# A change to a kernel

A Trainium2 kernel in Tile. Each change is traced through the code before it is run; then its result is given, and at the end why.

## The inputs

From the reference program:

~~~python
D_MODEL = 1024
BATCH = 1
SEQ = 256
DEPTH = 1
CHUNK = 64
QBLOCK = 128
SB_HEADS = 8
SB_HEAD_DIM = 64
SB_WIDTH = SB_HEADS * SB_HEAD_DIM
HG_HEADS = 8
HG_KDIM = 64
HG_VDIM = 64
HG_WIDTH = HG_HEADS * HG_KDIM
HG_VWIDTH = HG_HEADS * HG_VDIM
N_BRANCHES = 2
N_GROUPS = 4
EXPERTS_PER_GROUP = 4
N_EXPERTS = N_GROUPS * EXPERTS_PER_GROUP
TOP_K_INNER = 2
D_EXPERT = 512
IN_COLS = 3 * SB_WIDTH + 2 * HG_WIDTH + 2 * HG_VWIDTH + N_BRANCHES * D_MODEL
EPS = 1e-6
kernel_name = 'hybrid_stickbreak_hgrn2_hmoe'
_drawn_inputs = setup_inputs
def setup_inputs(seed: int = 0) -> dict:
    key = jax.random.key(seed)
    ks = jax.random.split(key, 17)
    f32 = jnp.float32
    def nrm(k, shape, scale):
        return jax.random.normal(k, shape, f32) * scale
    return {
        'x': nrm(ks[0], (BATCH, SEQ, D_MODEL), 1.0),
        'ln1_g': 1.0 + nrm(ks[1], (DEPTH, D_MODEL), 0.02),
        'w_in': nrm(ks[2], (DEPTH, D_MODEL, IN_COLS), D_MODEL ** -0.5),
        'w_branch_sb': nrm(ks[3], (DEPTH, SB_WIDTH, D_MODEL), SB_WIDTH ** -0.5),
        'w_branch_hg': nrm(ks[4], (DEPTH, HG_VWIDTH, D_MODEL), HG_VWIDTH ** -0.5),
        'hg_norm_g': 1.0 + nrm(ks[5], (DEPTH, HG_VWIDTH), 0.02),
        'hg_lb_logits': nrm(ks[6], (DEPTH + 1, HG_WIDTH), 0.1),
        'w_out': nrm(ks[7], (DEPTH, D_MODEL, D_MODEL), D_MODEL ** -0.5),
        'ln2_g': 1.0 + nrm(ks[8], (DEPTH, D_MODEL), 0.02),
        'w_router_group': nrm(ks[9], (DEPTH, D_MODEL, N_GROUPS), D_MODEL ** -0.5),
        'b_router_group': nrm(ks[10], (DEPTH, N_GROUPS), 0.01),
        'w_router_expert': nrm(ks[11], (DEPTH, D_MODEL, N_EXPERTS), D_MODEL ** -0.5),
        'b_router_expert': nrm(ks[12], (DEPTH, N_EXPERTS), 0.01),
        'w_exp_gate': nrm(ks[13], (DEPTH, N_EXPERTS, D_MODEL, D_EXPERT), D_MODEL ** -0.5),
        'w_exp_up': nrm(ks[14], (DEPTH, N_EXPERTS, D_MODEL, D_EXPERT), D_MODEL ** -0.5),
        'w_exp_down': nrm(ks[15], (DEPTH, N_EXPERTS, D_EXPERT, D_MODEL), D_EXPERT ** -0.5),
        'final_g': 1.0 + nrm(ks[16], (D_MODEL,), 0.02),
    }
def setup_inputs(seed=0):
    import zlib
    import numpy as np
    out = dict(_drawn_inputs(seed))
    spreads = {}
    factors = {'hg_norm_g': 5.07,
     'hg_lb_logits': 3.515,
     'ln2_g': 3.441,
     'b_router_group': 5.835,
     'b_router_expert': 6.584,
     'final_g': 2.864}
    for name, (base, spread) in spreads.items():
        noise = np.random.default_rng([zlib.crc32(name.encode()), seed]).standard_normal(out[name].shape)
        drawn = base * np.exp(spread * noise) if base else spread * noise
        out[name] = __import__('jax').numpy.asarray(drawn.astype(out[name].dtype))
    for name, factor in factors.items():
        out[name] = (out[name] * factor).astype(out[name].dtype)
    return out
~~~

## The kernel

This version passes the check below. Parts that the changes do not touch are left out, as marked.

~~~python
import contextlib
from contextlib import ExitStack
import concourse.bass as bass
import concourse.tile as tile
from concourse import mybir
from concourse.masks import make_identity
from concourse._compat import with_exitstack
F32 = mybir.dt.float32
F32R = mybir.dt.float32r
BF16 = mybir.dt.bfloat16
I32 = mybir.dt.int32
AF = mybir.ActivationFunctionType
ALU = mybir.AluOpType
AX = mybir.AxisListType
PSUM = bass.MemoryType.PSUM
P = 128
NTOK = 256
D = 1024
KT = D // P
NE = 16
DE = 512
CAP = 64
EPS = 1e-6
THRESH = CAP
@with_exitstack
def hybrid_kernel(ctx: ExitStack, tc: tile.TileContext, x, ln1_g, w_in, w_bsb, w_bhg, hg_norm_g,
                  hg_lb, w_out, ln2_g, w_rg, b_rg, w_re, b_re, w_gate, w_up, w_down, final_g, out):
    nc = tc.nc
    cp = ctx.enter_context(tc.tile_pool(name="cp", bufs=1))
    bp = ctx.enter_context(tc.tile_pool(name="bp", bufs=1, reuse_waits="tile"))
    ps = ctx.enter_context(tc.tile_pool(name="ps", bufs=1, space=PSUM, reuse_waits="tile"))
    x, ln1_g, w_in, w_bsb, w_bhg = x[0], ln1_g[0], w_in[0], w_bsb[0], w_bhg[0]
    hg_norm_g, w_out, ln2_g = hg_norm_g[0], w_out[0], ln2_g[0]
    w_rg, b_rg, w_re, b_re = w_rg[0], b_rg[0], w_re[0], b_re[0]
    w_gate, w_up, w_down = w_gate[0], w_up[0], w_down[0]
# ... lines 36 to 38 left out
    def nosync(ins, after):
        tc.add_manual_dep(ins, after.name, mybir.DependencyInfo(
            mybir.DependencyClass.NoSync, mybir.DependencyReason.DATA), reason="table order")
    def act_set(name):
        ld = nc.scalar.preload_act_table_set(name).ins
        for i in special + barrier:
            nosync(ld, i)
        special.clear()
        barrier[:] = [ld]
    def act(out_, in_, func, **kw):
        i = nc.scalar.activation(out_, in_, func, **kw)
        if func in (AF.Exp, AF.Ln, AF.Sigmoid, AF.Silu):
            for b in barrier:
                nosync(i.ins, b)
            special.append(i.ins)
        return i
    EXPLN, SIGM, SILU = "natural_log_exp_and_others", "sigmoid_and_others", "silu_and_others"
    ctx.enter_context(tc.manual_schedule(engines={mybir.EngineType.PE}))
    def blk(tag, shape, dt=F32, name=None):
        return bp.tile([P] + list(shape), dt, name=name or tag, tag=tag)
    x2 = blk("x", [2, D], name="x2")
    xv = x.rearrange("(t p) d -> p t d", p=P)
    for c0 in (0, 512):
        nc.sync.dma_start(x2[:, :, c0:c0 + 512], xv[:, :, c0:c0 + 512])
    rowt = blk("w0", [6, P], name="rowt")
    rowa, rows = rowt[0:8, 0], rowt[0:20, 1]
    nc.scalar.dma_start(rowa, ln1_g.rearrange("(k p) -> k p", p=P))
    act_set(EXPLN)
    nc.scalar.dma_start(rows[0:8], hg_lb.rearrange("r (k p) -> (r k) p", p=P))
    nc.scalar.dma_start(rows[8:12], hg_norm_g.rearrange("(k p) -> k p", p=P))
    nc.scalar.dma_start(rows[12:20], ln2_g.rearrange("(k p) -> k p", p=P))
    row4 = rowt[:, 2:6].rearrange("p a b -> p (a b)")
    nc.scalar.dma_start(row4[0:2], ln2_g.rearrange("(k c) -> k c", c=512))
    ident = cp.tile([P, P], F32, name="ident")
    make_identity(nc, ident)
    epst = cp.tile([P, 1], F32, name="epst")
    nc.vector.memset(epst, EPS)
    LV = [1, 2, 4, 8, 16, 32, 64]
# ... lines 77 to 79 left out
    tro = cp.tile([P, 2, P], F32R, name="tro")
# ... lines 81 to 85 left out
    for c0 in (0, 256):
# ... lines 87 to 98 left out
    def level_masks(after):
        nosync(nc.gpsimd.memset(lmask, 1.0).ins, after)
        for i, B in enumerate(LV):
            mv = lmask[:, i].rearrange("p (n b) -> p n b", b=B)
            n = 64 // B
            nc.gpsimd.affine_select(mv, mv, [[-2 * B, n], [0, B]], ALU.is_ge, 0.0, base=0,
                                    channel_multiplier=1)
            nc.gpsimd.affine_select(mv, mv, [[2 * B, n], [0, B]], ALU.is_ge, 0.0, base=B - 1,
                                    channel_multiplier=-1)
    iota1 = cp.tile([P, CAP], F32, name="iota1")
    nc.gpsimd.iota(iota1, [[1, CAP]], base=512, channel_multiplier=0,
                   allow_small_or_imprecise_dtypes=True)
    trib = cp.tile([P, P], BF16, name="trib")
    nc.gpsimd.memset(trib, 1.0)
    nc.gpsimd.affine_select(trib, trib, [[1, P]], ALU.is_ge, 0.0, base=0, channel_multiplier=-1)
    nc.gpsimd.affine_select(trib, trib, [[-1, P]], ALU.not_equal, 512.0, base=0, channel_multiplier=1)
    oneb = cp.tile([P, P], BF16, name="oneb")
    nc.vector.memset(oneb, 1.0)
    ltri = cp.tile([P, 4, 4], F32, name="ltri")
    nc.gpsimd.memset(ltri, 1.0)
    nc.gpsimd.affine_select(ltri, ltri, [[1, 4], [-1, 4]], ALU.is_gt, 0.0, base=0, channel_multiplier=0)
    def warm(n, tag):
        pw = ps.tile([P, P], F32, name="warm%d" % warm.n, tag=tag)
        warm.n += 1
        for i in range(n):
            nc.tensor.matmul(pw, ident, ident, start=True, stop=True)
    warm.n = 0
    warm(5, "A1")
    pts = [ps.tile([P, 2, NTOK], F32, name="pt%d" % k2, tag=["B0", "B1", "C0", "C1"][k2]) for k2 in range(4)]
    def x_tr(k):
        for t in range(2):
            nc.tensor.transpose(pts[k // 2][:, k % 2, t * P:(t + 1) * P], x2[:, t, k * P:(k + 1) * P], ident)
    g1c = cp.tile([P, 8], F32, name="g1c")
    cols = cp.tile([P, 28], F32, name="cols")
    pcol = ps.tile([P, 32], F32, name="pcol", tag="D0")
    nc.tensor.transpose(pcol[:, 0:8], rowa, ident[:8, :8])
    marks = {"g1c": nc.vector.tensor_copy(g1c, pcol[:, 0:8]).ins}
    warm(2, "A1")
    for k in range(KT):
        x_tr(k)
    def rms_scale(dst, ss, n, nm):
        v = cp.tile(list(ss.shape), F32, name="v_" + nm)
        y = cp.tile(list(ss.shape), F32, name="y_" + nm)
        act(y, ss, AF.Ln, bias=epst, scale=1.0 / n)
        marks["half"] = nc.vector.tensor_scalar(v, ss, -0.5 / n, -0.5 * EPS, ALU.mult, ALU.add).ins
        marks["exp"] = act(y, y, AF.Exp, scale=-0.5).ins
        nc.vector.tensor_scalar(v, y, y, v, ALU.mult, ALU.mult)
        nc.vector.tensor_scalar(dst, v, 1.5, y, ALU.add, ALU.mult)
    ring = ["r%d" % i for i in range(3)]
    state = {"n": 0, "tags": list(ring)}
    def load(src, shape, tag=None, parts=1):
        tags = state["tags"]
        load.n += 1
        if tag is None:
            tag = tags[state["n"] % len(tags)]
            state["n"] += 1
        w = blk(tag, shape, name="wt%d" % load.n)
        if parts == 1:
            nc.sync.dma_start(w, src)
        return w
    load.n = 0
    def split(raw, shape, k, pieces=1, pool=()):
        split.n += 1
        h = blk("sh%d" % (split.n % 2), shape, F32R, name="h%s" % k)
        l = blk("sl%d" % (split.n % 2), shape, F32R, name="l%s" % k)
        n = shape[0] // pieces
        for i in range(pieces):
            sl = slice(i * n, i * n + n)
            marks["split"] = act(h[:, sl], raw[:, sl], AF.Copy).ins
            low = (nc.gpsimd if i in pool else nc.vector).tensor_sub(l[:, sl], raw[:, sl], h[:, sl].bitcast(F32))
        marks["low"] = low.ins
        return h, l
    split.n = 0
    def mm3(dst, pairs):
        n = len(pairs)
        for i, ((ah, al), (bh, bl)) in enumerate(pairs):
            nc.tensor.matmul(dst, ah, bh, start=i == 0, stop=False)
            nc.tensor.matmul(dst, ah, bl, start=False, stop=False)
            nc.tensor.matmul(dst, al, bh, start=False, stop=i == n - 1)
    wv = w_in.rearrange("(k p) c -> p k c", p=P)
    COLS = [8, 9, 6, 7, 12, 13, 0, 2, 1, 3]
    WIDE = [4, 10, 14, 16, 18, 20]
    NCH = len(COLS)
    NUN = NCH + 2 * len(WIDE)
    chunks = {}
    def pre(n):
        if NCH <= n < NUN:
            c, kh = WIDE[(n - NCH) // 2], (n - NCH) % 2
            raw = load(wv[:, 4 * kh:4 * kh + 4, c * 256:c * 256 + 512], [4, 512])
            chunks[n] = split(raw, [4, 512], "p%d_%d" % (c, kh), pieces=2)
        elif n < NCH:
            c = COLS[n]
            raw = load(wv[:, :, c * 256:(c + 1) * 256], [KT, 256], parts=2 if n == 1 else 1)
            for k in (0, 4) if n == 1 else ():
                nc.sync.dma_start(raw[:, k:k + 4], wv[:, k:k + 4, c * 256:(c + 1) * 256])
            chunks[n] = split(raw, [KT, 256], "p%d" % c, pieces=2)
    hTH = blk("tH", [KT, NTOK], F32R, "hTH")
    hTL = blk("tL", [KT, NTOK], F32R, "hTL")
    xn = blk("m0", [2, D], name="xn")
    ss1 = cp.tile([P, 2], F32, name="ss1")
    ssp = cp.tile([P, 2, 2], F32, name="ssp")
    fac = cst[:, 1344:1600]
    def first():
        raw = load(None, [KT, 256], parts=4)
        c = COLS[0] * 256
        h = blk("sh1", [KT, 256], F32R, name="hfirst")
        l = blk("sl1", [KT, 256], F32R, name="lfirst")
        for i in range(4):
            nc.sync.dma_start(raw[:, 2 * i:2 * i + 2], wv[:, 2 * i:2 * i + 2, c:c + 256])
        prev = {}
        def then(key, i):
            if key in prev:
                nosync(i.ins, prev[key])
            prev[key] = i.ins
            return i.ins
        def gh(k):
            marks["hT"] = then("act", act(hTH[:, k], pts[k // 2][:, k % 2], AF.Copy, scale=g1c[:, k:k + 1]))
        def gl(k):
            marks["hL"] = then("dve", nc.vector.scalar_tensor_tensor(
                hTL[:, k], pts[k // 2][:, k % 2], g1c[:, k:k + 1], hTH[:, k].bitcast(F32), ALU.mult, ALU.subtract))
        def wh(i):
            sl = slice(2 * i, 2 * i + 2)
            if i < 1:
                then("dve", nc.vector.tensor_copy(h[:, sl], raw[:, sl]))
            else:
                marks["split"] = then("act", act(h[:, sl], raw[:, sl], AF.Copy))
        def wl(i):
            sl = slice(2 * i, 2 * i + 2)
            eng, key = (nc.vector, "dve") if i == 2 else (nc.gpsimd, "pool")
            return then(key, eng.tensor_sub(l[:, sl], raw[:, sl], h[:, sl].bitcast(F32)))
        def sq(t, c0):
            y, s = x2[:, t, c0:c0 + 512], ssp[:, c0 // 512, t:t + 1]
            if t:
                then("dve", nc.vector.scalar_tensor_tensor(xn[:, t, c0:c0 + 512], y, 1.0, y, ALU.mult, ALU.mult,
                                                           accum_out=s))
            else:
                then("act", act(xn[:, t, c0:c0 + 512], y, AF.Square, accum_out=s))
        prev["dve"] = marks["g1c"]
        sq(0, 0)
        sq(1, 0)
        for k in range(6):
            gh(k)
            if k < 2:
                gl(k)
            if k == 0:
                wh(0)
            if k == 4:
                wh(1)
        wl(0)
        wl(1)
        wh(2)
        gh(6)
        gh(7)
        wh(3)
        for k in range(2, KT):
            gl(k)
        marks["low"] = wl(3)
        wl(2)
        sq(0, 512)
        sq(1, 512)
        marks["hT"], marks["wl"] = prev["act"], prev["dve"]
        level_masks(marks["low"])
        chunks[0] = h, l
        split.n = 1
    first()
    def factors():
        with tc.issue_after(marks["hT"]), tc.issue_after(marks["wl"]), tc.high_priority():
            nc.vector.tensor_add(ss1, ssp[:, 0], ssp[:, 1])
            for t in range(2):
                rms_scale(ss1[:, t:t + 1], ss1[:, t:t + 1], D, "n1%d" % t)
            for t in range(2):
                marks["dg"] = nc.vector.tensor_scalar(xn[:, 0, t * P:t * P + P], ident, ss1[:, t:t + 1], -1.0,
                                                      ALU.mult, ALU.mult).ins
    def spread():
        pf = ps.tile([P, NTOK], F32, name="pf", tag="D1")
        for t in range(2):
            nc.tensor.matmul(pf[:, t * P:t * P + P], negone, xn[:, 0, t * P:t * P + P], start=True, stop=True)
        nc.vector.tensor_copy(fac, pf)
    factors()
    facb = fac[:, None, :].to_broadcast([P, 2, NTOK])
    gsb = blk("gs", [2, D], name="gsb")
    ghg = blk("gh", [2, D], name="ghg")
    qkT = blk("m0", [2, 4, NTOK], name="qkT")
    vv = blk("m1", [2, 2, 512], name="vv")
    QZ = blk("m2", [4, 2, NTOK], name="QZ")
# ... lines 284 to 287 left out
    qk0 = esg[:, 0]
    with tc.issue_after(marks["low"]):
        nc.gpsimd.memset(QZ, 0.0)
    qs = blk("m5", [4, NTOK], name="qs")
    ngc, g2c = cols[:, 8:12], cols[:, 12:20]
    g2p = cols[:, 20:28].rearrange("p (r k) -> p k r", k=2)
    lb = cp.tile([P, 4], F32, name="lb")
    oml = cp.tile([P, 4], F32, name="oml")
    def vectors():
        pcol = ps.tile([P, 32], F32, name="pcol2", tag="D0")
        nc.tensor.transpose(pcol[:, 0:20], rows, ident[:20, :20])
        for r in range(4):
            nc.tensor.transpose(pcol[:, 20 + 2 * r:22 + 2 * r], row4[0:2, r::4], ident[:2, :2])
        nc.vector.tensor_copy(cols, pcol[:, 0:28])
        lbm = cp.tile([P, 4], F32, name="lbm")
        nc.vector.tensor_max(lbm, cols[:, 0:4], cols[:, 4:8])
        lbe = cp.tile([P, 2, 4], F32, name="lbe")
# ... lines 305 to 309 left out
        nc.vector.tensor_mul(lb, lbe[:, 0], lbm)
        nc.vector.tensor_scalar(oml, lb, -1.0, 1.0, ALU.mult, ALU.add)
        nc.vector.tensor_scalar_mul(ngc, ngc, -0.5)
    pps = {}
    def wide(n, t):
        g, kh = (n - NCH) // 2, (n - NCH) % 2
        wh, wl = chunks[n]
        if kh == 0:
            pps[g, t] = ps.tile([P, 512], F32, name="pv%d_%d" % (g, t), tag="A%d" % t)
        pp = pps[g, t]
        sl = slice(t * P, (t + 1) * P)
        for k in range(4):
            hh, hl = hTH[:, 4 * kh + k, sl], hTL[:, 4 * kh + k, sl]
            nc.tensor.matmul(pp, hh, wh[:, k], start=kh == k == 0, stop=False)
            nc.tensor.matmul(pp, hh, wl[:, k], start=False, stop=False)
            nc.tensor.matmul(pp, hl, wh[:, k], start=False, stop=kh == 1 and k == 3)
        return pp
    def half(n, m):
        wh, wl = chunks[n]
        if m == 0:
            pps[n] = ps.tile([P, 2, 256], F32, name="pp%d" % n, tag="%s%d" % ("B" if n in (2, 3) else "A", n % 2))
        pp = pps[n]
        if n == 0:
            part = ((wh, hTH), (wh, hTL), (wl, hTH))
            todo = [(0, 0), (0, 1), (1, 0), (1, 1), (0, 2), (0, 3), (1, 2), (1, 3), (2, 0), (2, 1), (0, 4), (0, 5),
                    (1, 4), (1, 5), (2, 2), (2, 3), (0, 6), (0, 7), (1, 6), (1, 7), (2, 6), (2, 7), (2, 4), (2, 5)]
            for i, k in todo if m == 0 else ():
                w, h = part[i]
                for j in range(2):
                    nc.tensor.matmul(pp[:, j], w[:, k, j * P:j * P + P], h[:, k], start=(i, k, j) == (0, 0, 0),
                                     stop=(i, k) == todo[-1], skip_group_check=True)
            return pp
        sl = slice(m * P, (m + 1) * P)
        if n == 1:
            for k0 in (0, 4):
                for i, (w, h) in enumerate(((wh, hTH), (wh, hTL), (wl, hTH))):
                    for k in range(k0, k0 + 4):
                        nc.tensor.matmul(pp[:, m], w[:, k, sl], h[:, k], start=i == k == 0, stop=i == 2 and k == KT - 1)
            return pp
        mm3(pp[:, m], [((wh[:, k, sl], wl[:, k, sl]), (hTH[:, k], hTL[:, k])) for k in range(KT)])
        return pp
    def ev_f(i, pp):
        sl = slice(2 * i, 2 * i + 2)
        nc.vector.tensor_mul(fE[:, sl], pp, facb)
        act(fE[:, sl], fE[:, sl], AF.Sigmoid)
        for j in range(2 * i, 2 * i + 2):
            nc.vector.tensor_scalar(fE[:, j], fE[:, j], oml[:, j:j + 1], lb[:, j:j + 1], ALU.mult, ALU.add)
        nc.vector.tensor_scalar(kS[:, sl], fE[:, sl], -1.0, 1.0, ALU.mult, ALU.add)
    def ev_q(i, pp):
        sl = slice(2 * i, 2 * i + 2)
        nc.vector.tensor_mul(qk0[:, sl], pp, facb)
        act(qs[:, sl], qk0[:, sl], AF.Sigmoid)
        nc.vector.tensor_mul(qs[:, sl], qs[:, sl], qk0[:, sl])
        nc.gpsimd.tensor_mul(qk0[:, sl], qs[:, sl], kS[:, sl])
        for h in range(2):
            r = slice(h * 64, h * 64 + 64)
            nc.vector.tensor_mul(QZ[r, sl, h], qs[r, sl], fE[r, sl])
    def ev_g(i, pp):
        sl = slice(2 * i, 2 * i + 2)
        gq = qs[:, sl]
        nc.vector.tensor_mul(gq, pp, facb)
        act(sgt[:, sl], gq, AF.Sigmoid)
        for j in range(2):
            nc.vector.scalar_tensor_tensor(sgt[:, 2 * i + j], gq[:, j], ngc[:, 2 * i + j:2 * i + j + 1],
                                           sgt[:, 2 * i + j], ALU.mult, ALU.mult)
# ... lines 375 to 377 left out
    dg = cp.tile([P, 2, 8], F32, name="dg")
    E = {1: fE.rearrange("p a n -> p (a n)")}
    ebuf = m7[:, 1]
    def diag():
        pd = ps.tile([P, 2, 4, 2], F32, name="pd", tag="C0")
        for t in range(2):
            for hp in range(4):
                nc.tensor.matmul(pd[:, t, hp], qk0[:, hp, t * P:(t + 1) * P], bone2, start=True, stop=True)
        nc.vector.tensor_copy(dg, pd.rearrange("p t a b -> p t (a b)"))
        for t in range(2):
            nc.gpsimd.tensor_mul(at[:, t], ident[:, None, :].to_broadcast([P, 8, P]),
                                 dg[:, t, :, None].to_broadcast([P, 8, P]))
    def level(i):
        B = LV[i]
        n = 64 // B
        for t in range(2):
            pl = ps.tile([P, 4, 2, 64], F32, name="pl%d_%d" % (i, t), tag="C%d" % t)
# ... lines 395 to 416 left out
    def cross():
        for g in range(2):
            pl = ps.tile([P, 2, 2, P], F32, name="px%d" % g, tag="C%d" % g)
            for j in range(2):
                hp = 2 * g + j
                nc.tensor.matmul(pl[:, j], kS[:, hp, 0:P], QZ[:, hp, :, P:256], start=True, stop=True)
            nc.vector.tensor_copy(ax[:, 4 * g:4 * g + 4], pl.rearrange("p a h n -> p (a h) n"))
# ... lines 424 to 427 left out
    def hg_o(g):
        po = pos[g] = ps.tile([P, 2, NTOK], F32, name="po%d" % g, tag="C%d" % g)
# ... lines 430 to 441 left out
    def hg_m(g):
        s = slice(2 * g, 2 * g + 2)
        pm = ps.tile([P, 2, NTOK], F32, name="pm%d" % g, tag="B%d" % g)
# ... lines 445 to 457 left out
    def hg_y(g):
        s = slice(2 * g, 2 * g + 2)
        yhg, o = yhgs[0], osb[:, 0, s]
        act(yhg[0][:, s], o, AF.Copy)
        marks["dve"] = nc.vector.tensor_sub(yhg[1][:, s], o, yhg[0][:, s].bitcast(F32)).ins
    wks, us, zs = {}, {}, {}
    def sb_z(hp):
        wk = wks[hp] = blk("w%d" % (hp % 2), [2, 2, 384], name="sbw%d" % hp)
        us[hp] = [blk("yh" + "ab"[h], [2, 384], F32R, name="sbu%d%d" % (hp, h)) for h in range(2)]
        for h in range(2):
            zs[hp, h] = ps.tile([P, 384], F32, name="z%d_%d" % (hp, h), tag="B%d" % h)
        for k0, q0, c0 in ((0, 0, 0), (P, P, 256)):
# ... lines 470 to 485 left out
    def sb_t(hp):
        for h in range(2):
            z = zs[hp, h]
            for i in range(2):
                u = us[hp][h][:, i]
                nc.tensor.matmul(z, trir, u, start=False, stop=False, skip_group_check=True)
                nc.tensor.matmul(z[:, 128:256], oner, u[:, 256:384], start=False, stop=i == 1,
                                 skip_group_check=True)
        for h in range(2):
            a, z = wks[hp][:, h, 1], zs[hp, h]
# ... lines 496 to 499 left out
    def sb_av(hp):
        py = ps.tile([P, NTOK], F32, name="py%d" % hp, tag="D%d" % (hp % 2))
        for kt, q0, c0, st in ((0, 0, 0, True), (1, P, 256, False)):
            for h in range(2):
                hd = 2 * hp + h
                nc.tensor.matmul(py[h * 64:h * 64 + 64, q0:256], vv[:, 0, kt, hd * 64:hd * 64 + 64],
                                 wks[hp][:, h, 1, c0:c0 + 256 - q0], start=st, stop=not st,
                                 skip_group_check=True)
        act(ysb[:, 0, hp], py, AF.Copy)
        nc.vector.tensor_sub(ysb[:, 1, hp], py, ysb[:, 0, hp].bitcast(F32))
    tasks = {(0, 0): [vectors], (1, 0): [spread, lambda: ev_f(0, pps[0])], (4, 1): [diag], (5, 0): [lambda: level(0)], (6, 0): [lambda: level(1)], (7, 0): [lambda: level(2)],
             (8, 0): [lambda: sb_z(0)], (8, 1): [lambda: level(3)], (9, 0): [lambda: sb_t(0)],
             (9, 1): [lambda: level(4)], (10, 0): [lambda: sb_z(1)], (10, 1): [lambda: level(5)],
             (11, 0): [lambda: sb_t(1)], (11, 1): [lambda: level(6)],
             (12, 0): [lambda: sb_av(0), lambda: sb_av(1), lambda: sb_z(2)], (12, 1): [cross], (13, 0): [lambda: sb_t(2)],
             (13, 1): [lambda: sb_z(3)], (14, 0): [lambda: sb_av(2)], (14, 1): [lambda: sb_t(3)],
             (15, 0): [lambda: hg_o(0)], (15, 1): [lambda: sb_av(3), lambda: hg_o(1)],
             (16, 0): [lambda: hg_m(0)], (16, 1): [lambda: hg_m(1)],
             (18, 1): [lambda: hg_y(0)], (19, 1): [lambda: hg_y(1)]}
    SIG0 = 18
    for n in range(NUN):
        if n == 0:
            with tc.issue_after(marks["hT"]), tc.issue_after(marks["half"]):
                pre(1)
        else:
            with tc.issue_after(marks["exp"]), tc.issue_after(marks["dg"]):
                pre(n + 1)
        if n == 6:
            act_set(EXPLN)
        if n == SIG0:
            act_set(SIGM)
        if n >= SIG0:
            c, t = divmod(n - SIG0, 2)
            gq = gsb[:, t, 512 * c:512 * c + 512]
            act(gq, gq, AF.Sigmoid)
        for m in range(2):
            if n >= NCH:
# ... lines 537 to 540 left out
                elif g < 2:
                    nc.vector.tensor_scalar_mul(vv[:, g, m], pp, ss1[:, m:m + 1])
                else:
                    gt = gsb if g < 4 else ghg
                    act(gt[:, m, 512 * (g % 2):512 * (g % 2) + 512], pp, AF.Copy if n < SIG0 else AF.Sigmoid,
                        scale=ss1[:, m:m + 1])
            else:
                pp = half(n, m)
            if m == 1 and n < NCH:
                i = n % 2
                if n == 0:
                    act_set(SIGM)
                if n < 2:
                    if n:
# ... lines 555 to 557 left out
                elif n < 6:
                    ev_g(i, pp)
                else:
                    sl = slice(2 * (n // 8), 2 * (n // 8) + 2)
                    if i == 0:
# ... lines 563 to 569 left out
    wr = cp.tile([P, KT, 20], F32, name="wr")
    br = cp.tile([P, 20], F32, name="br")
# ... lines 572 to 583 left out
    V = nc.vector
    def pre2(n):
# ... lines 586 to 588 left out
        elif n < 8:
# ... lines 590 to 593 left out
            if n == 7:
                h = blk("ys", [4, 512], F32R, "ho3")
                l = [blk(tg, [2, 512], F32R, "lo3" + tg) for tg in ("yha", "yhb")]
                def part(i):
                    sl = slice(2 * i, 2 * i + 2)
                    act(h[:, sl], raw[:, sl], AF.Copy)
                    nc.gpsimd.tensor_sub(l[i], raw[:, sl], h[:, sl].bitcast(F32))
# ... lines 601 to 608 left out
    def project(n, t):
        b = n // 2
        y = ([ysb[:, 0], ysb[:, 1]], yhgs[0])[b]
        wh, wl = post[n]
        pb = ps.tile([P, 512], F32, name="pb%d_%d" % (n, t), tag="A%d" % t)
        sl = slice(t * P, t * P + P)
        for k in range(4):
            nc.tensor.matmul(pb, y[0][:, k, sl], wh[:, k], start=k == 0, stop=False)
            nc.tensor.matmul(pb, y[0][:, k, sl], wl[:, k], start=False, stop=False)
            nc.tensor.matmul(pb, y[1][:, k, sl], wh[:, k], start=False, stop=k == 3)
        return pb
    def merge(n, t, pb):
        b, c = divmod(n, 2)
        cs = slice(512 * c, 512 * c + 512)
        gt = (gsb, ghg)[b][:, t, cs]
        V.tensor_mul(gt, gt, pb)
        if b == 1:
            marks["mg"] = V.tensor_add(gt, gt, gsb[:, t, cs]).ins
    ptm = {}
    def m_tr(c, t):
        for k in range(4):
            if t == 0 and k % 2 == 0:
                ptm[c, k // 2] = ps.tile([P, 2, NTOK], F32, name="ptm%d%d" % (c, k // 2), tag="BC"[c] + str(k // 2))
            nc.tensor.transpose(ptm[c, k // 2][:, k % 2, t * P:t * P + P],
                                ghg[:, t, (4 * c + k) * P:(4 * c + k) * P + P], ident)
    def m_split(c):
        for k2 in range(2):
            s = slice(4 * c + 2 * k2, 4 * c + 2 * k2 + 2)
            marks["mH"] = act(mH[:, s], ptm[c, k2], AF.Copy).ins
            marks["mL"] = V.tensor_sub(mL[:, s], ptm[c, k2], mH[:, s].bitcast(F32)).ins
# ... lines 639 to 652 left out
    plg = ps.tile([P, 2, 32], F32, name="plg", tag="D0")
    ss2 = cp.tile([P, 2, 4], F32, name="ss2")
    xta = cp.tile([P, 2, P], F32, name="xta")
    xH = blk("gs", [2, D], F32R, "xH")
    xL = blk("gh", [2, D], F32R, "xL")
    def small(name, shape, dt=F32):
        return cp.tile([P] + shape, dt, name=name)
    def o_tr(c, t, tag="D1", dst=xta):
        ptr = ps.tile([P, 2, P], F32, name="ptr%d%d" % (c, t), tag=tag)
        for j in range(2):
            nc.tensor.transpose(ptr[:, j], x2[:, t, c * 256 + j * P:c * 256 + j * P + P], ident)
        with tc.high_priority():
            marks["tr"] = V.tensor_copy(dst, ptr).ins
    def o_lg(c, t, src=xta):
        for j in range(2):
            nc.tensor.matmul(plg[:, t, 0:20], src[:, j], wr[:, 2 * c + j],
                             start=(c == 0 and j == 0 and t == 0), stop=(c == 3 and j == 1),
                             skip_group_check=True)
    def o_add(t, c0, c1, pp):
        return V.tensor_add(x2[:, t, c0:c1], x2[:, t, c0:c1], pp).ins
    def o_sq(i, t, c0, c1):
        return act(xL[:, t, c0:c1], x2[:, t, c0:c1], AF.Square, accum_out=ss2[:, t, i:i + 1]).ins
    def rows4(xx, t, c0, c1):
        k = c0 // 512 * 512
        return xx[:, t, k:k + 512].rearrange("q (r p) -> q r p", r=4)[:, :, (c0 - k) // 4:(c1 - k) // 4]
    def chan4(t, c0, c1):
        return x2[:, t, c0:c1].rearrange("q (p r) -> q r p", r=4)
    def o_h(t, c0, c1):
        act(rows4(xH, t, c0, c1), chan4(t, c0, c1), AF.Copy)
    def o_l(t, c0, c1, eng=nc.gpsimd):
        eng.tensor_sub(rows4(xL, t, c0, c1), chan4(t, c0, c1), rows4(xH, t, c0, c1).bitcast(F32))
    def o_ev(i, t, c0, c1, pp):
        o_add(t, c0, c1, pp)
        o_sq(i, t, c0, c1)
        o_h(t, c0, c1)
        o_l(t, c0, c1)
# ... lines 689 to 696 left out
    prks = []
    def onehot(q, t, pos=None):
        pos = posm[:, t] if pos is None else pos
        return V.tensor_tensor(Sr[:, t * 256:t * 256 + 256].rearrange("p (e c) -> p e c", e=4),
                        iota1[:, None, :].to_broadcast([P, 4, CAP]),
                        pos[:, 4 * q:4 * q + 4, None].to_broadcast([P, 4, CAP]), ALU.is_equal).ins
    def rms_last(dst, ss, b):
        eng = V
        y, w = b[:, 2:3], b[:, 3:4]
        act(y, ss, AF.Ln, bias=b[:, 0:1], scale=1.0 / D)
        eng.tensor_scalar(w, ss, -0.5 / D, b[:, 1:2], ALU.mult, ALU.add)
        last = act(y, y, AF.Exp, scale=-0.5).ins
        eng.tensor_scalar(w, y, y, w, ALU.mult, ALU.mult)
        marks["rms"] = eng.tensor_scalar(dst, w, 1.5, y, ALU.add, ALU.mult).ins
        return last
    def rms_first(b, ss):
        V.tensor_scalar(b[:, 0:1], ss, 1.0 / D, EPS, ALU.mult, ALU.add)
        V.tensor_scalar_mul(b[:, 1:2], b[:, 0:1], -0.5)
    def rms_second(b, ss):
        i = V.tensor_scalar(b[:, 0:1], ss, 1.0 / D, b[:, 0:1], ALU.mult, ALU.add).ins
        return i, V.tensor_scalar_mul(b[:, 1:2], b[:, 0:1], -0.5).ins
    def route_rms(t, i, ss):
        rms_last(sc[:, t:t + 1], ss, sb3[:, t])
    def route_pre(t):
        rms_first(sb3[:, t], ss2[:, t, 0:1])
# ... lines 722 to 735 left out
    def route_pos(t):
        if t == 0:
            prks.append(ps.tile([P, 3, NE], F32, name="prk", tag="C1"))
        prk = prks[0]
        if t == 0:
            nc.tensor.matmul(prk[:, 0], trib, self_[:, 0], start=True, stop=True)
        else:
            nc.tensor.matmul(prk[:, 1], oneb, self_[:, 0], start=True, stop=False)
            nc.tensor.matmul(prk[:, 1], trib, self_[:, 1], start=False, stop=True)
    def keep_pos(t):
        return V.tensor_copy(posm[:, t], prks[0][:, t]).ins
    def gather0(t, ks=range(KT)):
        for k in ks:
            for i, xx in enumerate((xH, xL)):
                nc.tensor.matmul(pgs[k // 2][:, k % 2], xx[:, t, k * P:k * P + P],
                                 Sr[:, t * 256:t * 256 + 256],
                                 start=(t == 0 and i == 0 and k % 2 == 0), stop=(t == 1 and i == 1),
                                 skip_group_check=True)
    act_set(EXPLN)
    pq = {}
    def o_mm(n, t, ks=range(4)):
        kh, c = divmod(n - 4, 2)
        wh, wl = post[n]
        if kh == 0 and ks[0] == 0:
            pq[c, t] = ps.tile([P, 512], F32, name="pq%d%d" % (c, t), tag="AB"[c] + str(t))
        sl = slice(t * P, t * P + P)
        for k in ks:
            a, b = mH[:, 4 * kh + k, sl], mL[:, 4 * kh + k, sl]
            nc.tensor.matmul(pq[c, t], a, wh[k], start=kh == k == 0, stop=False)
            nc.tensor.matmul(pq[c, t], a, wl[k], start=False, stop=False)
            nc.tensor.matmul(pq[c, t], b, wh[k], start=False, stop=kh == 1 and k == 3)
# ... lines 767 to 787 left out
    todo = {(6, 0): [(o_tr, 0, 0)], (6, 1): [(o_lg, 0, 0), (o_tr, 1, 0)], (6, 2): [(o_lg, 1, 0), (o_tr, 2, 0)],
            (6, 3): [(o_lg, 2, 0), (o_tr, 3, 0)], (7, 0): [(o_lg, 3, 0)],
            (7, 1): [(o_tr, 0, 1), (route_rank, 0)], (7, 2): [(o_lg, 0, 1), (o_tr, 1, 1)], (7, 3): [(o_lg, 1, 1), (route_pos, 0)]}
# ... lines 791 to 803 left out
    pgs = [ps.tile([P, 2, 256], F32, name="pg0_%d" % k2, tag=["A0", "C0", "B0", "A1"][k2]) for k2 in range(4)]
    PYT = ["B1", "D1", "D0", "C1"]
    py = {}
    def residual(i):
        t, dh = divmod(i, 2)
        py[i] = ps.tile([P, 512], F32, name="py_%d" % i, tag=PYT[i])
        for j, xx in enumerate((xH, xL)):
            nc.tensor.matmul(py[i], idr,
                             xx[:, t, 512 * dh:512 * dh + 512].rearrange("q (r p) -> q p r", r=4),
                             start=j == 0, stop=False, skip_group_check=True)
    def queue(*ins):
        for i0, i1 in zip(ins, ins[1:]):
            nosync(i1, i0)
# ... lines 817 to 872 left out
    NP = NE // 2
    wts = {}
    def load_gu(p):
        for nm, w in (("g", w_gate), ("u", w_up)):
            for kh in range(2):
                for j in range(2):
                    wts[nm, p, j, kh] = load(
                        w[2 * p + j].rearrange("(k p r) f -> p k r f", p=P, r=4)[:, kh], [4, DE],
                        tag="x" if (nm, p, j, kh) == ("u", 0, 1, 1) else None)
# ... lines 882 to 908 left out
    def wtile():
        wtile.n += 1
        return ("C0", "B0")[wtile.n % 2]
    wtile.n = 0
    def gather(q):
# ... lines 914 to 917 left out
        for k2 in range(KT // 2):
            pg = pgs[k2] if q == 0 else ps.tile([P, 2, 256], F32, name="pg%d_%d" % (q, k2), tag=wtile())
# ... lines 920 to 935 left out
    def prep(p):
        pw = ps.tile([P, 512], F32, name="pw%d" % p, tag=wtile())
        sv = [Sq[:, t * 256 + (p % 2) * P:t * 256 + (p % 2) * P + P] for t in range(2)]
        for t in range(2):
            nc.tensor.matmul(pw[:, 256:259], sv[t], caug[:, t, p], start=t == 0, stop=t == 1)
        for t in range(2):
            nc.tensor.transpose(pw[:, t * P:t * P + P], sv[t], ident)
        for j in range(2):
            V.tensor_copy(cwall[j * 64:j * 64 + 64, p, 0:1], pw[j * 64:j * 64 + 64, 256 + j:257 + j])
        V.tensor_copy(cwall[:, p, 1:2], pw[:, 258:259])
        act(STa[:, p % 2], pw[:, 0:256], AF.Copy)
    def gateup(p, nm):
        pt = ps.tile([P, DE], F32, name="p%s%d" % (nm, p), tag="A0" if nm == "g" else "A1")
        xg = xgs[p // 2][:, :, (p % 2) * P:(p % 2) * P + P]
        for k in range(KT):
            for j in range(2):
                nc.tensor.matmul(pt[j * 64:j * 64 + 64], xg[:, k, j * 64:j * 64 + 64],
                                 wts[nm, p, j, k // 4][:, k % 4], start=k == 0, stop=k == KT - 1)
        return pt
    def mid(p, pgt, put):
        act(abuf, pgt, AF.Silu, scale=cwall[:, p, 1:2])
        V.scalar_tensor_tensor(abuf, put, cwall[:, p, 1:2], abuf, ALU.mult, ALU.mult)
        pT = ps.tile([P, 4, P], F32, name="pT%d" % p, tag=wtile())
        for f in range(4):
            nc.tensor.transpose(pT[:, f], abuf[:, f // 2 * 256 + f % 2:f // 2 * 256 + 256:2], ident)
        V.tensor_copy(aT_, pT)
    def down(p, c0, c1, between=None):
        pd = ps.tile([P, c1 - c0], F32, name="pd%d_%d" % (p, c0), tag=wtile())
        dh, o = c0 // 512, c0 // 512 * 512
        for f in range(4):
            if f == 2 and between:
                between()
            for j in range(2):
                nc.tensor.matmul(pd[j * 64:j * 64 + 64], aT_[:, f, j * 64:j * 64 + 64],
                                 wts["d", p, j, dh][:, f // 2, f % 2, c0 - o:c1 - o], start=f == 0, stop=f == 3)
        return pd
    def down_rows(p):
        pds = [ps.tile([P, 512], F32, name="pd%d_%d" % (p, c), tag=wtile()) for c in range(2)]
        for f in range(4):
            for c in range(2):
                for j in range(2):
                    nc.tensor.matmul(pds[c][j * 64:j * 64 + 64], aT_[:, f, j * 64:j * 64 + 64],
                                     wts["d", p, j, f // 2][:, f % 2, 512 * c:512 * c + 512],
                                     start=f == 0, stop=f == 3)
        return pds
    def weigh(p, pd, yh, c0, c1):
        act(yh[:, 0, c0:c1], pd, AF.Copy, scale=cwall[:, p, 0:1])
        V.scalar_tensor_tensor(yh[:, 1, c0:c1], pd, cwall[:, p, 0:1], yh[:, 0, c0:c1].bitcast(F32),
                               ALU.mult, ALU.subtract)
    def total(t, c0, c1):
        return py[2 * t + c0 // 512][:, c0 % 512:c0 % 512 + c1 - c0]
    def scatter(p, yh, c0, c1):
        for t in range(2):
            for hl in range(2):
                nc.tensor.matmul(total(t, c0, c1), STa[:, p % 2, t * P:t * P + P], yh[:, hl, c0:c1],
                                 start=False, stop=False, skip_group_check=True)
    gf = {}
    def load_gain():
        gf["g"] = blk("tH", [2, D], name="gfin")
        nc.sync.dma_start(gf["g"][:, 0], final_g.unsqueeze(0).to_broadcast([P, D]))
# ... lines 996 to 1026 left out
    sq = blk("w0", [2, D], name="sq")
# ... lines 1028 to 1031 left out
    PARTS = [(0, 512), (512, 768), (768, 1024)]
    def fin_sq(t, i, src):
        c0, c1 = PARTS[i]
        y, s = src(t, c0, c1), ss3[:, t, i:i + 1]
        if (t, i) == (1, 2):
            z = sq[:, t, c0:c1]
            V.tensor_copy(z, y)
            return V.scalar_tensor_tensor(junk[:, t, c0:c1], z, 1.0, z, ALU.mult, ALU.mult, accum_out=s)
        return act(junk[:, t, c0:c1], y, AF.Square, accum_out=s)
    def fin_mul(t, i, src):
        c0, c1 = PARTS[i]
        i = V.tensor_mul(sq[:, t, c0:c1], src(t, c0, c1), gf["g"][:, 0, c0:c1]).ins
        if marks.get("mul"):
            nosync(i, marks["mul"])
        marks["mul"] = i
    def fin_first():
        i = V.tensor_add(ss3[:, :, 3], ss3[:, :, 0], ss3[:, :, 1]).ins
        if marks.get("mul"):
            nosync(i, marks["mul"])
        for t in range(2):
            rms_first(rb3[:, t], ss3[:, t, 3:4])
# ... lines 1053 to 1084 left out
        act(ylast, pd, AF.Copy, scale=cwall[:, p, 0:1])
# ... lines 1086 to 1092 left out
    with tc.If(over > THRESH):
# ... lines 1094 to 1104 left out
        for k in range(KT):
            pt = ps.tile([P, NTOK], F32, name="dpt%d" % k, tag="A%d" % (k % 2))
# ... lines 1107 to 1112 left out
        for e in range(NE):
# ... lines 1114 to 1118 left out
            for nm in "gu":
                for t in range(2):
                    pgu[nm, t] = ps.tile([P, DE], F32, name="d%s%d%d" % (nm, e, t),
# ... lines 1122 to 1130 left out
            for t in range(2):
                act(ad[:, t], pgu["g", t], AF.Silu)
                V.tensor_mul(ad[:, t], ad[:, t], pgu["u", t])
                pT = ps.tile([P, 4, P], F32, name="dT%d%d" % (e, t), tag="C%d" % t)
# ... lines 1135 to 1137 left out
            for dh in range(2):
                ds = slice(512 * dh, 512 * dh + 512)
                wdn = load(w_down[e].rearrange("(k p) d -> p k d", p=P)[:, :, ds], [4, 512])
                for t in range(2):
                    pd = ps.tile([P, 512], F32, name="dd%d%d%d" % (e, dh, t), tag="D%d" % t)
# ... lines 1143 to 1145 left out
        def whole(t, c0, c1):
            return yd[:, t, c0:c1]
# ... lines 1148 to 1154 left out
_INS = ['x', 'ln1_g', 'w_in', 'w_branch_sb', 'w_branch_hg', 'hg_norm_g', 'hg_lb_logits', 'w_out', 'ln2_g',
        'w_router_group', 'b_router_group', 'w_router_expert', 'b_router_expert',
        'w_exp_gate', 'w_exp_up', 'w_exp_down', 'final_g']
_OUTS = [((1, 256, 1024), 'float32')]
def kernel(**inputs):
# ... lines 1160 to 1166 left out
    for name in _INS:
        a = _np.ascontiguousarray(inputs[name])
        arrays[f"in_{name}_dram"] = a
        args.append(nc.dram_tensor(f"in_{name}_dram", a.shape, _mybir.dt.from_np(a.dtype), kind="ExternalInput").ap())
    for i, (shape, dtype) in enumerate(_OUTS):
        dt = _mybir.dt.from_np(_np.dtype(dtype))
        args.append(nc.dram_tensor(f"out_{i}_dram", shape, dt, kind="ExternalOutput").ap())
# ... lines 1174 to 1179 left out
~~~

## The check

Each version is built for the chip and then run in the instruction-level simulator with its race detector on. The run must end, and the outputs must be finite and agree with the reference within bounds. A version can fail by a data race, a semaphore race, a deadlock, NaN or inf, wrong values, a read of memory that it has not written, or a refusal by the build. The simulator fills memory that was never written with NaN and refuses most reads of bytes that still belong to an earlier tile. Tile gives a tile its slot at its first write; tiles of one tag take their slots in the order in which the code first writes them, while other ready work may be reordered; a deadlock over slots is found when the kernel is built. The race detector takes semaphore waits and drains, with what follows from them, as order. Queue order serves between TensorE's matmuls and transposes, except in the row-tile case below; on another engine it does not order a compute instruction's write after an earlier compute instruction's read, whatever the distance. It also counts as data races, when nothing orders them, two engines on one PSUM bank and 32-partition quadrant, reads included; two matmuls from different row tiles of one tiling mode into one bank and quadrant; and two Pool instructions in which different Q7 cores both read or both write the same 16 partitions, the cores being counted from each operand's start partition. A wait on an engine's compute instruction covers its earlier compute instructions. Most reads of SBUF or PSUM bytes last written under another tensor's name are refused, padding included.

## Change 1, to the kernel above

~~~diff
--- before.py
+++ after.py
@@ -58,17 +58,27 @@
         return bp.tile([P] + list(shape), dt, name=name or tag, tag=tag)
     x2 = blk("x", [2, D], name="x2")
     xv = x.rearrange("(t p) d -> p t d", p=P)
+    raw0 = blk("r0", [KT, 256], name="wt0")
+    raw1 = blk("r1", [KT, 256], name="wt1")
+    rowt = blk("w0", [6, P], name="rowt")
+    rowa, rows = rowt[0:8, 0], rowt[0:20, 1]
+    row4 = rowt[:, 2:6].rearrange("p a b -> p (a b)")
+    nc.scalar.dma_start(rowa, ln1_g.rearrange("(k p) -> k p", p=P))
+    act_set(EXPLN)
+    wv = w_in.rearrange("(k p) c -> p k c", p=P)
+    COLS = [8, 9, 6, 7, 12, 13, 0, 2, 1, 3]
+    def early(raw, c, k, n):
+        nc.sync.dma_start(raw[:, k:k + n], wv[:, k:k + n, COLS[c] * 256:(COLS[c] + 1) * 256])
     for c0 in (0, 512):
         nc.sync.dma_start(x2[:, :, c0:c0 + 512], xv[:, :, c0:c0 + 512])
-    rowt = blk("w0", [6, P], name="rowt")
-    rowa, rows = rowt[0:8, 0], rowt[0:20, 1]
-    nc.scalar.dma_start(rowa, ln1_g.rearrange("(k p) -> k p", p=P))
-    act_set(EXPLN)
-    nc.scalar.dma_start(rows[0:8], hg_lb.rearrange("r (k p) -> (r k) p", p=P))
-    nc.scalar.dma_start(rows[8:12], hg_norm_g.rearrange("(k p) -> k p", p=P))
-    nc.scalar.dma_start(rows[12:20], ln2_g.rearrange("(k p) -> k p", p=P))
-    row4 = rowt[:, 2:6].rearrange("p a b -> p (a b)")
-    nc.scalar.dma_start(row4[0:2], ln2_g.rearrange("(k c) -> k c", c=512))
+        for k in (c0 // 128, c0 // 128 + 2):
+            early(raw0, 0, k, 2)
+    for k in (0, 4):
+        early(raw1, 1, k, 4)
+    nc.sync.dma_start(rows[0:8], hg_lb.rearrange("r (k p) -> (r k) p", p=P))
+    nc.sync.dma_start(rows[8:12], hg_norm_g.rearrange("(k p) -> k p", p=P))
+    nc.sync.dma_start(rows[12:20], ln2_g.rearrange("(k p) -> k p", p=P))
+    nc.sync.dma_start(row4[0:2], ln2_g.rearrange("(k c) -> k c", c=512))
     ident = cp.tile([P, P], F32, name="ident")
     make_identity(nc, ident)
     epst = cp.tile([P, 1], F32, name="epst")
@@ -133,8 +143,7 @@
     pcol = ps.tile([P, 32], F32, name="pcol", tag="D0")
     nc.tensor.transpose(pcol[:, 0:8], rowa, ident[:8, :8])
     marks = {"g1c": nc.vector.tensor_copy(g1c, pcol[:, 0:8]).ins}
-    warm(2, "A1")
-    for k in range(KT):
+    for k in range(4):
         x_tr(k)
     def rms_scale(dst, ss, n, nm):
         v = cp.tile(list(ss.shape), F32, name="v_" + nm)
@@ -145,7 +154,7 @@
         nc.vector.tensor_scalar(v, y, y, v, ALU.mult, ALU.mult)
         nc.vector.tensor_scalar(dst, v, 1.5, y, ALU.add, ALU.mult)
     ring = ["r%d" % i for i in range(3)]
-    state = {"n": 0, "tags": list(ring)}
+    state = {"n": 2, "tags": list(ring)}
     def load(src, shape, tag=None, parts=1):
         tags = state["tags"]
         load.n += 1
@@ -175,8 +184,6 @@
             nc.tensor.matmul(dst, ah, bh, start=i == 0, stop=False)
             nc.tensor.matmul(dst, ah, bl, start=False, stop=False)
             nc.tensor.matmul(dst, al, bh, start=False, stop=i == n - 1)
-    wv = w_in.rearrange("(k p) c -> p k c", p=P)
-    COLS = [8, 9, 6, 7, 12, 13, 0, 2, 1, 3]
     WIDE = [4, 10, 14, 16, 18, 20]
     NCH = len(COLS)
     NUN = NCH + 2 * len(WIDE)
@@ -188,9 +195,7 @@
             chunks[n] = split(raw, [4, 512], "p%d_%d" % (c, kh), pieces=2)
         elif n < NCH:
             c = COLS[n]
-            raw = load(wv[:, :, c * 256:(c + 1) * 256], [KT, 256], parts=2 if n == 1 else 1)
-            for k in (0, 4) if n == 1 else ():
-                nc.sync.dma_start(raw[:, k:k + 4], wv[:, k:k + 4, c * 256:(c + 1) * 256])
+            raw = load(wv[:, :, c * 256:(c + 1) * 256], [KT, 256])
             chunks[n] = split(raw, [KT, 256], "p%d" % c, pieces=2)
     hTH = blk("tH", [KT, NTOK], F32R, "hTH")
     hTL = blk("tL", [KT, NTOK], F32R, "hTL")
@@ -199,12 +204,11 @@
     ssp = cp.tile([P, 2, 2], F32, name="ssp")
     fac = cst[:, 1344:1600]
     def first():
-        raw = load(None, [KT, 256], parts=4)
-        c = COLS[0] * 256
+        raw = raw0
         h = blk("sh1", [KT, 256], F32R, name="hfirst")
         l = blk("sl1", [KT, 256], F32R, name="lfirst")
-        for i in range(4):
-            nc.sync.dma_start(raw[:, 2 * i:2 * i + 2], wv[:, 2 * i:2 * i + 2, c:c + 256])
+        h1 = blk("sh0", [KT, 256], F32R, name="hsecond")
+        l1 = blk("sl0", [KT, 256], F32R, name="lsecond")
         prev = {}
         def then(key, i):
             if key in prev:
@@ -224,7 +228,7 @@
                 marks["split"] = then("act", act(h[:, sl], raw[:, sl], AF.Copy))
         def wl(i):
             sl = slice(2 * i, 2 * i + 2)
-            eng, key = (nc.vector, "dve") if i == 2 else (nc.gpsimd, "pool")
+            eng, key = (nc.vector, "dve") if i == 3 else (nc.gpsimd, "pool")
             return then(key, eng.tensor_sub(l[:, sl], raw[:, sl], h[:, sl].bitcast(F32)))
         def sq(t, c0):
             y, s = x2[:, t, c0:c0 + 512], ssp[:, c0 // 512, t:t + 1]
@@ -233,33 +237,50 @@
                                                            accum_out=s))
             else:
                 then("act", act(xn[:, t, c0:c0 + 512], y, AF.Square, accum_out=s))
+        def second(i):
+            sl = slice(4 * i, 4 * i + 4)
+            then("act", act(h1[:, sl], raw1[:, sl], AF.Copy))
+        def second_low(i):
+            sl = slice(4 * i, 4 * i + 4)
+            then("dve", nc.vector.tensor_sub(l1[:, sl], raw1[:, sl], h1[:, sl].bitcast(F32)))
         prev["dve"] = marks["g1c"]
+        wh(0)
+        gh(0)
+        gh(1)
+        wl(0)
+        wh(1)
+        wl(1)
+        gl(0)
+        gl(1)
+        sq(1, 0)
+        gh(2)
+        gh(3)
+        gl(2)
+        gl(3)
         sq(0, 0)
-        sq(1, 0)
-        for k in range(6):
-            gh(k)
-            if k < 2:
-                gl(k)
-            if k == 0:
-                wh(0)
-            if k == 4:
-                wh(1)
-        wl(0)
-        wl(1)
+        gh(4)
+        gh(5)
         wh(2)
+        marks["low"] = wl(2)
+        gl(4)
+        gl(5)
         gh(6)
         gh(7)
         wh(3)
-        for k in range(2, KT):
-            gl(k)
-        marks["low"] = wl(3)
-        wl(2)
+        gl(6)
+        gl(7)
+        wl(3)
+        sq(1, 512)
+        second(0)
+        second_low(0)
         sq(0, 512)
-        sq(1, 512)
+        second(1)
         marks["hT"], marks["wl"] = prev["act"], prev["dve"]
+        marks["rest1"] = lambda: second_low(1)
         level_masks(marks["low"])
         chunks[0] = h, l
-        split.n = 1
+        chunks[1] = h1, l1
+        split.n = 2
     first()
     def factors():
         with tc.issue_after(marks["hT"]), tc.issue_after(marks["wl"]), tc.high_priority():
@@ -331,9 +352,13 @@
         pp = pps[n]
         if n == 0:
             part = ((wh, hTH), (wh, hTL), (wl, hTH))
-            todo = [(0, 0), (0, 1), (1, 0), (1, 1), (0, 2), (0, 3), (1, 2), (1, 3), (2, 0), (2, 1), (0, 4), (0, 5),
-                    (1, 4), (1, 5), (2, 2), (2, 3), (0, 6), (0, 7), (1, 6), (1, 7), (2, 6), (2, 7), (2, 4), (2, 5)]
-            for i, k in todo if m == 0 else ():
+            todo = [(0, 0), (0, 1), (1, 0), (1, 1), (0, 2), (0, 3), 4, 5, (2, 0), (2, 1), (1, 2), (1, 3), 6, 7, (2, 2),
+                    (2, 3)] + [(i, k) for k0 in (4, 6) for i in range(3) for k in (k0, k0 + 1)]
+            for step in todo if m == 0 else ():
+                if isinstance(step, int):
+                    x_tr(step)
+                    continue
+                i, k = step
                 w, h = part[i]
                 for j in range(2):
                     nc.tensor.matmul(pp[:, j], w[:, k, j * P:j * P + P], h[:, k], start=(i, k, j) == (0, 0, 0),
@@ -341,10 +366,11 @@
             return pp
         sl = slice(m * P, (m + 1) * P)
         if n == 1:
-            for k0 in (0, 4):
-                for i, (w, h) in enumerate(((wh, hTH), (wh, hTL), (wl, hTH))):
-                    for k in range(k0, k0 + 4):
-                        nc.tensor.matmul(pp[:, m], w[:, k, sl], h[:, k], start=i == k == 0, stop=i == 2 and k == KT - 1)
+            for i, (w, h) in enumerate(((wh, hTH), (wh, hTL), (wl, hTH))):
+                for k in range(4 * m, 4 * m + 4):
+                    for j in range(2):
+                        nc.tensor.matmul(pp[:, j], w[:, k, j * P:j * P + P], h[:, k], start=m == i == k == j == 0,
+                                         stop=i == 2 and k == KT - 1, skip_group_check=True)
             return pp
         mm3(pp[:, m], [((wh[:, k, sl], wl[:, k, sl]), (hTH[:, k], hTL[:, k])) for k in range(KT)])
         return pp
@@ -519,8 +545,8 @@
     SIG0 = 18
     for n in range(NUN):
         if n == 0:
-            with tc.issue_after(marks["hT"]), tc.issue_after(marks["half"]):
-                pre(1)
+            with tc.issue_after(marks["half"]):
+                marks["rest1"]()
         else:
             with tc.issue_after(marks["exp"]), tc.issue_after(marks["dg"]):
                 pre(n + 1)
~~~

### Trace

1. The hunks in order.
 - Loads: `raw0` (tag r0, name wt0) and `raw1` (tag r1, name wt1), [128, 8, 256] fp32. `early` fills them on the sync queue between the two halves of `x2`. The `rows` and `row4` loads move from the scalar to the sync queue.
 - `warm(2, "A1")` goes, and the x transposes before `first` shrink from k = 0..7 to k = 0..3.
 - `state["n"]` starts at 2. `wv` and `COLS` move up. `pre` loses its n == 1 branch.
 - `first`: uses `raw0`, adds `h1`/`l1` (tags sh0, sl0), adds `second` and `second_low`, and reorders everything. `wl(3)` is now on Vector and `wl(2)` on Pool. `split.n` = 2.
 - `half`, n == 0: integer steps 4, 5, 6, 7 call `x_tr` inside the matmul list.
 - `half`, n == 1: m now selects the half of k, and j selects the column half.
 - The main loop at n == 0 runs `marks["rest1"]()` instead of `pre(1)`.

2. Loads and the ring. Does every byte of `raw0` and `raw1` get written before it is read? For c0 = 0 the loop takes k = 0 and 2, for c0 = 512 it takes k = 4 and 6, two planes each, so planes 0..7 are covered. `raw1` receives planes 0..3 and 4..7. Column starts are COLS[0] = 8 and COLS[1] = 9 times 256, as in the earlier code. With `state["n"]` at 2, the first `load` takes r2, the next r0, then r1. That is the earlier rotation after two loads.

3. Names. `raw1` is named wt1, and the first `load` also makes `load.n` = 1 and so a second wt1, under tag r2. Loop tiles share their variable's name by default, so a repeated name is ordinary use. The two tiles have different tags, hence different slots. No fault follows from the printed lines.

4. The `rows` pieces. Rows 0..19 and `row4[0:2]` are written on the sync queue before `vectors` reads them in task (0, 0). The transfers have disjoint destinations, and Tile places the semaphores. Closed.

5. The x transposes and `pts`. The tiles are `pts[0]` (B0), `pts[1]` (B1), `pts[2]` (C0) and `pts[3]` (C1). `x_tr(k)` writes `pts[k // 2][:, k % 2, ...]`.
 - The remaining early loop, `for k in range(4): x_tr(k)`, writes `pts[0]` (k = 0, 1) and `pts[1]` (k = 2, 3).
 - `pts[2]` and `pts[3]` have as their only other writer `x_tr(step)` in `half`, at steps 4, 5, 6, 7.
 The question is when those steps are recorded relative to their readers.

6. Running `first()` by hand in its new order. `wh(0)`, then `gh(0)` and `gh(1)` read `pts[0]`, which is written. `gl(0)`, `gl(1)` likewise. `gh(2)`, `gh(3)`, `gl(2)`, `gl(3)` read `pts[1]`, which is written. Next comes `gh(4)`: `act(hTH[:, 4], pts[2][:, 0], AF.Copy, ...)`. At this point no instruction has written `pts[2]`. `gh(5)`, `gl(4)` and `gl(5)` do the same, and `gh(6)`, `gh(7)`, `gl(6)`, `gl(7)` read `pts[3]`, also unwritten.

7. Could the transposes still come first at run time? `first()` is called directly after its definition. `half(0, 0)` runs only in `for n in range(NUN)`, far below, through `pp = half(n, m)`. Tile derives its edges from the access history as instructions are traced. A read traced before the write makes a write-after-read edge: `x_tr(4)` has to wait for `gh(4)` and `gl(4)`, the opposite of what is meant. The Tensor engine is under `manual_schedule`, so its transposes also stay at their written position, behind the matmuls of `todo`. No line makes `gh(4)` wait for `x_tr(4)`, and the derived edge forbids that order on every schedule.

8. What does `gh(4)` then read? The banks behind C0 and C1 have no earlier printed writer: the warm tile uses A1, `pcol` uses D0, and `pts[0]`, `pts[1]` use B0, B1. The tile gets its slot at its first write, which is `x_tr(4)` and comes later. So the read concerns a tile that nothing has written. The Trainium skill's PSUM page says nothing resets PSUM data within a process, so on the chip leftovers would be read; the simulator fills unwritten memory with NaN and treats such a read as a fault. Whether the builder already objects to a reader without a slot is not shown by any printed line.

9. Does the wrong order also close a cycle? `gh(4)` waits only for `g1c` and its place behind `gh(3)` and `sq(0, 0)`. `x_tr(4)` waits for `gh(4)`. The matmuls on `hTH[:, 4]` wait for `gh(4)`. No edge leads back, so no hang follows.

10. Remaining places. `half` for n == 0: the 24 (i, k) pairs are all present: (0..2, 0..3) in the first list and (0..2, 4..7) in the comprehension, ending with (2, 7), which matches `todo[-1]`. Start is at (0, 0, 0) only; j = 1 finds its `has_written` bits clear and overwrites, which is the idiom in the skill's PSUM page for disjoint columns sharing a bank.

11. `half` for n == 1: m = 0 covers k = 0..3 and m = 1 covers k = 4..7, both with j = 0, 1, and the single start is at m = i = k = j = 0. The result is read after m = 1. The planes of `l1` 4..7 come from `second_low(1)`, recorded by `rest1` at n = 0, before `half(1, 1)`. Closed by the order of the loop.

12. Splits. `split.n` = 2 gives chunk 2 the tags sh1 and sl1, which chunk 0 held; at n = 0 nothing new asks for sh0. `wl(2)` on Pool reads SBUF only: `raw` and `h`. Legal.

13. Weighing. The loads, rotation, accumulation and splits close. The certain fault is the eight reads of `pts[2]` and `pts[3]` in `first()`, each recorded before its only writer in `half(0, 0)`. It is met at `gh(4)`, on any schedule. The forecast is a refused read of memory that was never written; a refusal by the builder for a reader without a slot is the nearest alternative.

Verdict before the run: it reads memory that it has not written, or goes out of bounds (chance of passing: 3 in 100).

### Result

The version read memory that it had not written, or went out of bounds.

~~~text
RuntimeError: Attempt to read data for psum tensor pt2_128 (id: 4) accessed memory that's uninitialized
~~~

## Why change 1 failed

Another version passed the same check. Against the failing version (the hunks that bear on the fault; 4 others are left out):

~~~diff
--- before.py
+++ after.py
@@ -253,23 +262,39 @@
         gl(0)
         gl(1)
         sq(1, 0)
+        mm(0, 0, 1)
+        mm(1, 0, 1)
         gh(2)
         gh(3)
+        mm(0, 2, 3)
+        x_tr(4)
+        x_tr(5)
         gl(2)
         gl(3)
         sq(0, 0)
+        mm(2, 0, 1)
+        mm(1, 2, 3)
+        x_tr(6)
+        x_tr(7)
+        mm(2, 2, 3)
         gh(4)
         gh(5)
         wh(2)
         marks["low"] = wl(2)
         gl(4)
         gl(5)
+        mm(0, 4, 5)
+        mm(1, 4, 5)
         gh(6)
         gh(7)
         wh(3)
         gl(6)
         gl(7)
+        mm(2, 4, 5)
+        mm(0, 6, 7)
+        mm(1, 6, 7)
         wl(3)
+        mm(2, 6, 7)
         sq(1, 512)
         second(0)
         second_low(0)
@@ -347,23 +371,11 @@
         return pp
     def half(n, m):
         wh, wl = chunks[n]
+        if n == 0:
+            return pps[0]
         if m == 0:
             pps[n] = ps.tile([P, 2, 256], F32, name="pp%d" % n, tag="%s%d" % ("B" if n in (2, 3) else "A", n % 2))
         pp = pps[n]
-        if n == 0:
-            part = ((wh, hTH), (wh, hTL), (wl, hTH))
-            todo = [(0, 0), (0, 1), (1, 0), (1, 1), (0, 2), (0, 3), 4, 5, (2, 0), (2, 1), (1, 2), (1, 3), 6, 7, (2, 2),
-                    (2, 3)] + [(i, k) for k0 in (4, 6) for i in range(3) for k in (k0, k0 + 1)]
-            for step in todo if m == 0 else ():
-                if isinstance(step, int):
-                    x_tr(step)
-                    continue
-                i, k = step
-                w, h = part[i]
-                for j in range(2):
-                    nc.tensor.matmul(pp[:, j], w[:, k, j * P:j * P + P], h[:, k], start=(i, k, j) == (0, 0, 0),
-                                     stop=(i, k) == todo[-1], skip_group_check=True)
-            return pp
         sl = slice(m * P, (m + 1) * P)
         if n == 1:
             for i, (w, h) in enumerate(((wh, hTH), (wh, hTL), (wl, hTH))):
~~~

`first()` is called before the main loop. Its calls `gh(4)`, `gh(5)`, `gl(4)` and `gl(5)` read `pts[2]`, and those with 6 and 7 read `pts[3]`. The change cut the early loop to `for k in range(4): x_tr(k)`, which writes only `pts[0]` and `pts[1]`. The writers of the other two, `x_tr(step)` for steps 4 to 7, stand in `half(0, 0)`, recorded much later. Dependencies are tracked from the access history, so in straight code like this no derived edge makes a read wait for a write traced after it; the write waits instead. The message names `pt2`, tag C0. The first such read in the code is `gh(4)`, so that is likely the one refused, though the message names no instruction.

The rule about order comes from the code and Tile's dependency tracking; the refusal of an unwritten read comes from the message.

The original kernel was protected by `for k in range(KT): x_tr(k)` ahead of `first()`. The repair calls `x_tr(4)` and `x_tr(5)` before `gh(4)`, and `x_tr(6)`, `x_tr(7)` before `gh(6)`, and takes the steps out of `half`. That is a cure.

A chip would be harmed (not run): the PSUM page says nothing resets its data within a process, so planes 4 to 7 of `hTH` and `hTL` would come from whatever the banks held.

The trace in hindsight. One statement is false, without bearing on the verdict: step 1 puts all of `early` between the two halves of `x2`, but only planes 0 to 3 of `raw0` are loaded there; its planes 4 to 7 and all of `raw1` follow the second half. Steps 5 to 7 decided it: the writer of `pts[2]` and `pts[3]` is recorded after its readers. Recounted, the reads are eight, `gh` and `gl` for k = 4 to 7, and the (i, k) pairs in the list are 12 plus 12. Step 8 left open whether the builder would object to a reader without a slot; the result settles that it did not, since the simulator raised the error. The printed hunks of the passing version do not touch the repeated name wt1 of step 3, the ring of step 2, the n == 1 accumulation of step 11 or the split tags of step 12; as 4 hunks are left out, the print does not show that they stand there unchanged. None of the steps that mattered rested on left-out lines.

To carry over. When a change moves producers on one engine into a helper that is called later, list for each tile the traced position of its write and of its reads: in Tile, in straight code, no derived edge makes a read traced before the write wait for it.
